# A change to a kernel

A Trainium2 kernel in Tile. Each change is traced through the code before it is run; then its result is given, and at the end why.

## The inputs

From the reference program:

~~~python
D_MODEL = 2048
BATCH = 1
SEQ = 256
DEPTH = 1
ATTN_WIDTH = D_MODEL // 2
RWKV_WIDTH = D_MODEL - ATTN_WIDTH
ATTN_HEAD_DIM = 64
ATTN_HEADS = ATTN_WIDTH // (2 * ATTN_HEAD_DIM)
RWKV_HEAD_SIZE = 64
RWKV_HEADS = RWKV_WIDTH // RWKV_HEAD_SIZE
DECAY_LORA = 64
ICLR_LORA = 64
GATE_LORA = 160
D_FF = 5632
Q_BLOCK = 128
LN_EPS = 1e-5
ATTN_NORM_EPS = 1e-5
GN_EPS = 64e-5
ATTN_COLS = 3 * ATTN_WIDTH
RWKV_COLS = 3 * RWKV_WIDTH + DECAY_LORA + ICLR_LORA + GATE_LORA
IN_COLS = ATTN_COLS + RWKV_COLS
kernel_name = "hymba_diffattn_rwkv7_macaron_deepnorm"
~~~

The reference program's inputs, by name, type and shape:

~~~text
x: float32 [1, 256, 2048]
ffn1_w_gate: float32 [1, 2048, 5632]
ffn1_w_up: float32 [1, 2048, 5632]
ffn1_w_down: float32 [1, 5632, 2048]
ln1_g: float32 [1, 2048]
ln1_b: float32 [1, 2048]
w_in: float32 [1, 2048, 6432]
lambda_q1: float32 [1, 64]
lambda_k1: float32 [1, 64]
lambda_q2: float32 [1, 64]
lambda_k2: float32 [1, 64]
attn_norm_g: float32 [1, 128]
rwkv_mu: float32 [1, 3360]
rwkv_w0: float32 [1, 1024]
rwkv_w2: float32 [1, 64, 1024]
rwkv_a0: float32 [1, 1024]
rwkv_a2: float32 [1, 64, 1024]
rwkv_g2: float32 [1, 160, 1024]
rwkv_k_k: float32 [1, 1024]
rwkv_k_a: float32 [1, 1024]
rwkv_r_k: float32 [1, 16, 64]
rwkv_gn_g: float32 [1, 1024]
rwkv_gn_b: float32 [1, 1024]
w_out: float32 [1, 2048, 2048]
ln2_g: float32 [1, 2048]
ln2_b: float32 [1, 2048]
ffn2_w_gate: float32 [1, 2048, 5632]
ffn2_w_up: float32 [1, 2048, 5632]
ffn2_w_down: float32 [1, 5632, 2048]
ln3_g: float32 [1, 2048]
ln3_b: float32 [1, 2048]
~~~

## The kernel

This version passes the check below. Parts that the changes do not touch are left out, as marked.

~~~python
import math
from contextlib import ExitStack
import numpy as np
import concourse.bass as bass
import concourse.tile as tile
from concourse import mybir
from concourse.masks import make_identity
F32 = mybir.dt.float32
F32R = mybir.dt.float32r
AF = mybir.ActivationFunctionType
ALU = mybir.AluOpType
AX = mybir.AxisListType
P = 128
D = 2048
S = 256
DFF = 5632
NB = 512
AW = 1024
NH = 8
ALPHA = 2.0 ** 0.25
LN_EPS = 1e-5
ATTN_EPS = 1e-5
GN_EPS = 64e-5
LAMBDA_INIT = 0.8 - 0.6 * math.exp(-0.3 * 0)
LDEC = math.exp(-0.5)
SCALE = 64 ** -0.5
LAG = {"ffn": 4, "mix": 2}
NW = {"ffn": 7, "mix": 5}
NRAW = 3
BANKS = {"tr": ("at", 2), "sm": ("sm", 2), "pr": ("pr", 1), "at": ("at", 2)}
BG = 1.6
AT = 0.5
def build(tc, A, out):
    nc = tc.nc
    ctx = ExitStack()
    cp = ctx.enter_context(tc.tile_pool(name="cp", bufs=1))
    sp = ctx.enter_context(tc.tile_pool(name="sp", bufs=2))
    hp = ctx.enter_context(tc.tile_pool(name="hp", bufs=1))
    xp = ctx.enter_context(tc.tile_pool(name="xp", bufs=1))
    wp = ctx.enter_context(tc.tile_pool(name="wp", bufs=1))
    dp = ctx.enter_context(tc.tile_pool(name="dp", bufs=1, space=bass.MemoryType.DRAM))
    pa = ctx.enter_context(tc.tile_pool(name="pa", bufs=3, space=bass.MemoryType.PSUM))
    hp.tile([P, 4 * (S + 2)], F32, tag="H3", name="h3")
    HT = {"lw": "H0", "T1": "H1", "T2": "H2", "k": "H4"}
    uid = [0]
    def nm(s):
        uid[0] += 1
        return f"{s}_{uid[0]}"
    V, SC, G, T = nc.vector, nc.scalar, nc.gpsimd, nc.tensor
    ident = cp.tile([P, P], F32, tag="ident", name="ident")
    make_identity(nc, ident)
    neghalf = cp.tile([P, 1], F32, tag="neghalf", name="neghalf")
    V.memset(neghalf, -0.5)
    xs = [dp.tile([P, D], F32, tag=f"xs{t}", name=f"xs{t}") for t in range(2)]
    xT = {}
    tr_bank = []
    def transpose_split(src, tt, q, store, on_dve=False):
        tr = tr_bank[-1]()
        for j in range(4):
            T.transpose(tr[:, j, :], src[:, j * P:(j + 1) * P], ident)
        split(tr, store, tt, q, on_dve)
    def split(src, store, tt, q, on_dve=False):
        hi = xp.tile([P, 4, P], F32R, tag=f"xh{tt}{q}", name=nm("xh"))
        lo = xp.tile([P, 4, P], F32R, tag=f"xl{tt}{q}", name=nm("xl"))
        (V.tensor_copy if on_dve else SC.copy)(out=hi, in_=src)
        V.tensor_tensor(out=lo, in0=src, in1=hi.bitcast(F32), op=ALU.subtract)
        store[(tt, q)] = (hi, lo)
    def x_lhs(tt, k):
        hi, lo = xT[(tt, k // 4)]
        return hi[:, k % 4, :], lo[:, k % 4, :]
    class Stream:
        def __init__(self):
            self.pend = []
            self.acc = {}
            self.bg = []
            self.credit = {}
            self.hooks = {}
            self.step = 0
            self.slot = 0
        def phase(self, name, pool):
            assert not self.pend
            self.name, self.pool, self.slot = name, pool, 0
        def mm(self, st, tt):
            blk, ki, n, wh, wl = st
            if ki == 0:
                self.acc[tt] = pa.tile([P, NB], F32, tag="acc", name=nm("acc"))
            acc = self.acc[tt]
            ks, w = blk["ks"], blk["w"]
            last = len(ks) - 1
            for j in range(n):
                hi, lo = blk["lhs"](tt, ks[ki + j][1])
                a = acc[:, :w]
                T.matmul(a, hi, wh[:, j, :w], start=(ki + j == 0), stop=False)
                T.matmul(a, hi, wl[:, j, :w], start=False, stop=False)
                T.matmul(a, lo, wh[:, j, :w], start=False, stop=(ki + j == last))
            if ki + n > last:
                blk["done"](tt, acc)
        def block(self, src, c0, w, ks, lhs, done):
            blk = dict(ks=ks, w=w, lhs=lhs, done=done)
            for ki in range(0, len(ks), 2):
                for f in self.hooks.get(self.step, ()):
                    f()
                self.step += 1
                n = 2
                r0 = ks[ki][0]
                raw = wp.tile([P, n, NB], F32, tag="raw", name=nm("raw"), bufs=NRAW)
                pool = wp if self.slot < NW["mix"] else self.pool
                wh, wl = (pool.tile([P, n, NB], F32R, tag=f"{t}{self.slot}", name=nm(t)) for t in ("wh", "wl"))
                self.slot = (self.slot + 1) % NW[self.name]
                g = 1 if self.step == 1 else n
                for k in range(0, n, g):
                    c = slice(k, k + g)
                    nc.sync.dma_start(out=raw[:, c, :w], in_=src[(r0 + k) * P:(r0 + k + g) * P, c0:c0 + w].rearrange("(k p) n -> p k n", p=P))
                for k in range(0, n, g):
                    c = slice(k, k + g)
                    SC.copy(out=wh[:, c, :w], in_=raw[:, c, :w])
                    V.tensor_tensor(out=wl[:, c, :w], in0=raw[:, c, :w], in1=wh[:, c, :w].bitcast(F32), op=ALU.subtract)
                st = (blk, ki, n, wh, wl)
                self.mm(st, 0)
                self.pend.append(st)
                if len(self.pend) > max(0, min(LAG[self.name], self.step // 4 - 1)):
                    self.mm(self.pend.pop(0), 1)
                self.run_bg()
        def flush(self):
            while self.pend:
                self.mm(self.pend.pop(0), 1)
        def spawn(self, gen, rate):
            self.bg.append(gen)
            self.credit[gen] = [0.0, rate]
        def run_bg(self):
            for g in list(self.bg):
                c = self.credit[g]
                c[0] = min(c[0], 0.0) + c[1]
                while c[0] > 0 and g in self.bg:
                    try:
                        cost = next(g)
                    except StopIteration:
                        self.bg.remove(g)
                        break
                    if cost is None:
                        break
                    c[0] -= cost
        def advance(self, g):
            try:
                return next(g) is not None
            except StopIteration:
                self.bg.remove(g)
                return True
        def drain(self, gens):
            while any(g in self.bg for g in gens):
                if not any([self.advance(g) for g in gens if g in self.bg]):
                    assert any([self.advance(g) for g in self.bg if g not in gens])
    stream = Stream()
    KX = [(k, k) for k in range(16)]
    def ln_tail(tt, y, st, gt, bt, last):
        mv = sp.tile([P, 2], F32, tag="mv", name=nm("mv"))
        V.bn_aggr(out=mv, in_=st)
        ve = sp.tile([P, 1], F32, tag="ve", name=nm("ve"))
        V.tensor_scalar(out=ve, in0=mv[:, 1:2], scalar1=LN_EPS, scalar2=None, op0=ALU.add)
        rs = sp.tile([P, 1], F32, tag="rs", name=nm("rs"))
        G.tensor_tensor(out=rs, in0=ve, in1=neghalf, op=ALU.pow)
        for q in range(4):
            c = slice(q * NB, (q + 1) * NB)
            yq = y[q]
            V.scalar_tensor_tensor(out=yq, in0=yq, scalar=mv[:, 0:1], in1=gt[:, c], op0=ALU.subtract, op1=ALU.mult)
            V.scalar_tensor_tensor(out=yq, in0=yq, scalar=rs, in1=bt[:, c], op0=ALU.mult, op1=ALU.add)
            if last:
                nc.sync.dma_start(out=out[tt * P:(tt + 1) * P, c], in_=yq)
            else:
                transpose_split(yq, tt, q, xT)
                nc.scalar.dma_start(out=xs[tt][:, c], in_=yq)
    def load_gb(pool, g, b, tg, tb, after=None):
        gt = (hp if tg == "J1" else pool).tile([P, D], F32, tag=tg, name=nm("lng"))
        bt = pool.tile([P, D], F32, tag=tb, name=nm("lnb"))
        if after is not None:
            G.tensor_copy(out=gt[:, 0:1], in_=after)
            G.tensor_copy(out=bt[:, 0:1], in_=after)
        nc.gpsimd.dma_start(out=gt, in_=g.to_broadcast([P, D]))
        nc.gpsimd.dma_start(out=bt, in_=b.to_broadcast([P, D]))
        return gt, bt
    def ffn(fp, wg, wu, wd, lg, lb, res, last, extra=None):
        y = [fp.tile([P, D], F32, tag=f"y{t}", name=nm("y")) for t in range(2)]
        st = [sp.tile([P, 4, 6], F32, tag=f"st{t}", name=nm("st"), bufs=1) for t in range(2)]
        gb = []
        j0 = 0
        for half, nj in enumerate((6, 5)):
            hT = {}
            sg = {}
            def gate_done(tt, acc):
                s = fp.tile([P, NB], F32, tag="sg", name=nm("sg"), bufs=2)
                SC.activation(out=s, in_=acc, func=AF.Silu)
                sg[tt] = s
            def up_done(tt, acc, j):
                h = fp.tile([P, NB], F32, tag="h", name=nm("h"), bufs=2)
                V.scalar_tensor_tensor(out=h, in0=sg[tt], scalar=0.5, in1=acc, op0=ALU.mult, op1=ALU.mult)
                tr = tr_bank[-1]()
                for i in range(4):
                    T.transpose(tr[:, i, :], h[:, i * P:(i + 1) * P], ident)
                if j < 3:
                    if tt == 0:
                        hT[j] = hp.tile([P, 4, 4, P], F32R, tag=f"J{j}", name=nm("hh"))
                    hi, lo = hT[j][:, 2 * tt], hT[j][:, 2 * tt + 1]
                else:
                    n = 3 * tt + j - 3
                    o = 8 if n == 3 else 0
                    hl = hp.tile([P, o + 8 * P], F32R, tag=f"H{n}", name=nm("hh"))
                    hi, lo = [hl[:, o + c:o + c + NB].rearrange("p (a b) -> p a b", a=4) for c in (0, NB)]
                SC.copy(out=hi, in_=tr)
                V.tensor_tensor(out=lo, in0=tr, in1=hi.bitcast(F32), op=ALU.subtract)
                hT[(tt, j)] = (hi, lo)
            for j in range(nj):
                c0 = (j0 + j) * NB
                stream.block(wg, c0, NB, KX, x_lhs, gate_done)
                stream.block(wu, c0, NB, KX, x_lhs, lambda tt, acc, j=j: up_done(tt, acc, j))
            def h_lhs(tt, k, hT=hT):
                hi, lo = hT[(tt, k // 4)]
                return hi[:, k % 4, :], lo[:, k % 4, :]
            if half == 0 and extra is not None:
                extra(hT[(0, 0)][0][:, 0, 0:1].bitcast(F32))
            if half == 1:
                gb = load_gb(fp, lg, lb, "lng", "lnb", hT[(0, 0)][0][:, 0, 0:1].bitcast(F32))
            def down_done(tt, acc, n, half=half, hT=hT):
                c = slice(n * NB, (n + 1) * NB)
                if half == 0:
                    rc = fp.tile([P, NB], F32, tag="rc", name=nm("rc"), bufs=2)
                    G.tensor_copy(out=rc[:, 0:1], in_=hT[(0, 0)][0][:, 0, 0:1].bitcast(F32))
                    nc.scalar.dma_start(out=rc, in_=res[tt][:, c])
                    V.scalar_tensor_tensor(out=y[tt][:, c], in0=rc, scalar=ALPHA, in1=acc, op0=ALU.mult, op1=ALU.add)
                else:
                    V.tensor_tensor(out=y[tt][:, c], in0=y[tt][:, c], in1=acc, op=ALU.add)
                    V.bn_stats(out=st[tt][:, n, :], in_=y[tt][:, c])
                    if n == 3:
                        ln_tail(tt, [y[tt][:, i * NB:(i + 1) * NB] for i in range(4)], st[tt], gb[0], gb[1], last)
            for n in range(4):
                ks = [(j0 * 4 + k, k) for k in range(nj * 4)]
                stream.block(wd, n * NB, NB, ks, h_lhs, lambda tt, acc, n=n, f=down_done: f(tt, acc, n))
            j0 += nj
    def mixer_consts(fp, after):
        sc = sp.tile([P, 1], F32, tag="sc", name="sc", bufs=1)
        with tc.issue_after(G.tensor_copy(out=sc, in_=after).ins):
            return mixer_tables(fp)
    def mixer_tables(fp):
        c = {}
        vr = fp.tile([96, P], F32, tag="vr", name="vr")
        V.memset(vr, 0.0)
        def rows(r, ap):
            n = ap.shape[-1] // P
            nc.gpsimd.dma_start(out=vr[r:r + n, :], in_=ap.rearrange("(r c) -> r c", c=P))
        mu = A["rwkv_mu"][0]
        rows(0, mu[0:3072])
        for i, k in enumerate(("rwkv_w0", "rwkv_a0", "rwkv_k_k", "rwkv_k_a")):
            rows(24 + 8 * i, A[k][0])
        nc.gpsimd.dma_start(out=vr[56:64, :], in_=A["rwkv_r_k"][0].rearrange("(r e) n -> r (e n)", e=2))
        rows(64, A["rwkv_gn_g"][0])
        rows(72, A["rwkv_gn_b"][0])
        rows(80, mu[3072:3328])
        nc.gpsimd.dma_start(out=vr[82:83, 0:32], in_=mu[3328:3360].rearrange("(r c) -> r c", r=1))
        rows(83, A["attn_norm_g"][0])
        vt = tr_bank[-1]()
        T.transpose(vt[:, 0, :96], vr, ident[:96, :96])
        vB = cp.tile([P, 96], F32, tag="vB", name="vB")
        V.tensor_copy(out=vB, in_=vt[:, 0, :96])
        om = cp.tile([P, 83], F32, tag="om", name="om")
        V.tensor_scalar(out=om, in0=vB[:, 0:83], scalar1=-1.0, scalar2=1.0, op0=ALU.mult, op1=ALU.add)
        c["om"] = om
        ge = cp.tile([P, 1], F32, tag="ge", name="ge")
        V.memset(ge, GN_EPS)
        c["ge"] = ge
        ng = cp.tile([P, 1], F32, tag="ng", name="ng")
        V.tensor_scalar(out=ng, in0=vB[:, 83:84], scalar1=1.0 - LAMBDA_INIT, scalar2=None, op0=ALU.mult)
        for k in ("maskq", "bones", "dist", "smask"):
            a = A[k]
            c[k] = cp.tile(list(a.shape), F32, tag=k, name=k)
            nc.gpsimd.dma_start(out=c[k], in_=a)
        lq = fp.tile([P, 4, 64], F32, tag="lq", name="lq")
        for i, k in enumerate(("lambda_q1", "lambda_k1", "lambda_q2", "lambda_k2")):
            nc.gpsimd.dma_start(out=lq[:, i, :], in_=A[k].to_broadcast([P, 64]))
        lp = fp.tile([P, 2, 64], F32, tag="lp", name="lp")
        V.tensor_tensor(out=lp, in0=lq[:, 0:4:2, :], in1=lq[:, 1:4:2, :], op=ALU.mult)
        ls = cp.tile([P, 2], F32, tag="ls", name="ls")
        V.tensor_reduce(out=ls, in_=lp, axis=AX.X, op=ALU.add)
        c["ls"] = ls
        c["vB"], c["ng"] = vB, ng
        return c
    def mix(mp, pq, C):
        vB, om = C["vB"], C["om"]
        def bank(tag, shape=(P, NB)):
            return pq.tile(list(shape), F32, tag=BANKS[tag][0], name=nm(tag), bufs=BANKS[tag][1])
# ... lines 289 to 292 left out
        neglam = cp.tile([P, 1], F32, tag="neglam", name="neglam")
        le = cp.tile([P, 2], F32, tag="le", name="le")
        SC.activation(out=le, in_=C["ls"], func=AF.Exp)
        V.tensor_tensor(out=neglam, in0=le[:, 1:2], in1=le[:, 0:1], op=ALU.subtract)
        V.tensor_scalar(out=neglam, in0=neglam, scalar1=-LAMBDA_INIT, scalar2=None, op0=ALU.add)
        def chan_major(acc, tt, widths, dst):
            tot = sum(widths)
            tm = mp.tile([P, NB], F32, tag="tm", name=nm("tm"), bufs=2)
            SC.copy(out=tm[:, :tot], in_=acc[:, :tot])
            tr = bank("tr", (P, 4, P))
            o = 0
            for i, w in enumerate(widths):
                T.transpose(tr[:w, i, :], tm[:, o:o + w], ident)
                o += w
            dst(tr)
        def shift(praw, i, mi, dst, n=P):
            df = mp.tile([P, S], F32, tag="itmp", name=nm("df"))
            SC.activation(out=df[:n], in_=praw[:n, i, 0:S], func=AF.Copy, scale=vB[:n, mi:mi + 1])
            x1 = praw[:n, i, 1:S + 1]
            d = df[:n]
            if len(dst.shape) == 3:
                x1 = x1.rearrange("p (c t) -> p c t", c=4)
                d = d.rearrange("p (c t) -> p c t", c=4)
            V.scalar_tensor_tensor(out=dst, in0=x1, scalar=om[:n, mi:mi + 1], in1=d, op0=ALU.mult, op1=ALU.add)
        def lora_done(tt, acc):
            if tt == 0:
                pr = hp.tile([P, 4, S + 1], F32, tag="J1", name=nm("praw"))
                V.memset(pr[:, :, 0:1], 0.0)
                lora["raw"] = pr
            pr = lora["raw"]
            def dst(tr):
                c = slice(1 + tt * P, 1 + (tt + 1) * P)
                V.tensor_copy(out=pr[:, 0:2, c], in_=tr[:, 0:2, :])
                V.tensor_copy(out=pr[0:32, 2, c], in_=tr[0:32, 2, :])
            chan_major(acc, tt, [P, P, 32], dst)
            if tt == 1:
                tw = mp.tile([P, S], F32, tag="tw", name="tw")
                g1 = mp.tile([P, S], F32, tag="gs1", name="gs1")
                g2 = mp.tile([32, S], F32, tag="gs2", name="gs2")
# ... lines 332 to 340 left out
        qq = hp.tile([P, 2, 4, S], F32, tag="J2", name="qq")
        Qt = mp.tile([P, 16 * S], F32, tag="Q", name="Q")
        Q = Qt.rearrange("p (a c e t) -> p a c e t", a=4, c=4, e=2)
        class Group:
            def __init__(self, g):
                self.AR = (hp, mp)[g].tile([P, 4, 4, 2, 64], F32, tag=("J0", "ARd")[g], name=nm("AR"))
                self.BK = mp.tile([P, 4, 4, 3, 64], F32, tag=("BKc", "BKd")[g], name=nm("BK"))
                self.vp = mp.tile([P, 4, 64 + S], F32, tag=("vv", "vvd")[g], name=nm("vv"))
                self.vv = self.vp[:, :, 64:]
                V.memset(self.vp[:, :, 0:64], 0.0)
                self.al, self.rh = self.AR[:, :, :, 0, :], self.AR[:, :, :, 1, :]
                self.be, self.ka, self.av = (self.BK[:, :, :, i, :] for i in range(3))
                self.tl = hp.tile([P, 4, S], F32, tag=HT["T2"], name=nm("tl")) if g == 0 else mp.tile([P, 4, S], F32, tag="tl", name=nm("tl"))
                self.cum = hp.tile([P, 4, S], F32, tag=HT["T1"], name=nm("cum")) if g == 0 else qq[:, 1]
        def rwkv_start(g, prev=None):
            gr = Group(g)
            st = {"prev": prev, "group": gr}
            if prev is not None:
                prev["next"] = st
            st["gen"] = rwkv_group(g, st)
            stream.spawn(st["gen"], BG)
            return st
        def rwkv_cols(g, st):
            gr = st["group"]
            def done(tt, acc, i):
                if tt == 0:
                    pr = hp.tile([P, 4, S + 1], F32, tag="J1" if g == 0 and i == 2 else "H3", name=nm("praw"))
                    V.memset(pr[:, :, 0:1], 0.0)
                    st["raw"] = pr
                pr = st["raw"]
                chan_major(acc, tt, [P] * 4, lambda tr: SC.copy(out=pr[:, :, 1 + tt * P:1 + (tt + 1) * P], in_=tr))
                if tt == 1:
                    for p in range(4):
                        d = (gr.rh[:, p], gr.ka[:, p], gr.vv[:, p, :])[i]
                        shift(pr, p, 8 * i + 4 * g + p, d)
                    st["rkv"[i]] = True
                    if i == 2:
                        st["gen2"] = rwkv_values(g, st)
                        stream.spawn(st["gen2"], BG)
            for i in (1, 0, 2):
                stream.block(w_in, R0 + i * AW + g * NB, NB, KX, x_lhs, lambda tt, acc, i=i: done(tt, acc, i))
        def col(i, g, p):
            k = 24 + 8 * i + 4 * g + p
            return vB[:, k:k + 1]
        def v4(t):
            return t.rearrange("p a (c t) -> p a c t", c=4)
        def t4(tag):
            return hp.tile([P, 4, S], F32, tag=HT[tag], name=nm(tag))
        def merge(x):
            return x.rearrange("p a c t -> p (a c) t")
        def rwkv_values(g, st):
# ... lines 392 to 395 left out
            SV = hp.tile([P, 4, 4, 2, 64], F32, tag="J1", name=nm("SV"))
# ... lines 397 to 416 left out
        def rwkv_group(g, st):
# ... lines 418 to 468 left out
            PC = mp.tile([P, 4, 4], F32, tag="PC", name=nm("PC"), bufs=2)
# ... lines 470 to 493 left out
            dU = dp.tile([64, 32, 32], F32, tag="dU", name=nm("dU"))
            dY = dp.tile([64, 32, 32], F32, tag="dY", name=nm("dY"))
            dYT = dp.tile([32, 32, 32], F32, tag="dYT", name=nm("dYT"))
# ... lines 497 to 501 left out
            U = hp.tile([64, 32, 32], F32, tag=HT["T1"], name=nm("U"))
            nc.scalar.dma_start(out=U, in_=dU)
            Y = hp.tile([64, 32, 32], F32, tag=HT["T2"], name=nm("Y"))
# ... lines 505 to 507 left out
            for j in range(31, 0, -1):
                tmp = mp.tile([64, 256], F32, tag="Rs", name=nm("itmp"))
# ... lines 510 to 520 left out
            SV = st["SV"]
            TT = hp.tile([P, 16, 64], F32, tag=HT["lw"], name=nm("TT"))
# ... lines 523 to 525 left out
            YT = hp.tile([P, 16, 32], F32, tag=HT["T1"], name=nm("YT"))
            PT = hp.tile([P, 16, 32], F32, tag=HT["T2"], name=nm("PT"))
# ... lines 528 to 550 left out
            BT = [hp.tile([P, 8, 2, 64], F32, tag=HT[f"T{i + 1}"], name=nm("BT")) for i in range(2)]
# ... lines 552 to 563 left out
            for c in range(4):
# ... lines 565 to 569 left out
                Rs = mp.tile([P, 4, 64], F32, tag="Rs", name=nm("Rs"))
# ... lines 571 to 580 left out
                if c < 3:
# ... lines 582 to 585 left out
                    Sn = mp.tile([P, 4, 64], F32, tag="St", name=nm("St"), bufs=2)
# ... lines 587 to 613 left out
            gt = (hp, mp)[g].tile([P, 2, NB], F32, tag=("J0", "ARd")[g], name=nm("g2"))
# ... lines 615 to 646 left out
            o = (hp, mp)[g].tile([P, 4, S], F32, tag=("H3", "vvd")[g], name=nm("og"))
# ... lines 648 to 660 left out
        def attn_cols(g):
            st = {"q": qq[:, g],
                  "k": hp.tile([P, 4, S], F32, tag=HT["k"], name=nm("k"))}
            vj = hp.tile([P, 2, NB], F32, tag="H5", name=nm("v"))
            vt = [vj[:, t] for t in range(2)]
            st["v"] = vt
            def vdone(tt, acc):
                SC.copy(out=vt[tt], in_=acc)
            def qkdone(tt, acc, n):
                chan_major(acc, tt, [P] * 4, lambda tr: SC.copy(out=st[n][:, :, tt * P:(tt + 1) * P], in_=tr))
                if n == "q" and tt == 1:
                    st["left"] = 2
                    st["gens"] = [attn_heads(g, st, (i, i + 2)) for i in range(2)]
                    for x in st["gens"]:
                        stream.spawn(x, AT)
# ... lines 676 to 679 left out
        def attn_heads(g, st, heads):
            q, k, vt = st["q"], st["k"], st["v"]
            W = 3 * P
            spans = [slice(0, P), slice(P, W)]
            for h in heads:
                slope = 2.0 ** (-8.0 * (4 * g + h + 1) / NH)
                s = mp.tile([P, 2, W], F32, tag="s", name=nm("s"), bufs=2)
                mx = mp.tile([P, 2, 2], F32, tag="mx", name=nm("mx"), bufs=2)
                sm = mp.tile([P, 2, 2], F32, tag="ssum", name=nm("ssum"), bufs=2)
                rr = mp.tile([P, 2, 2], F32, tag="rr", name=nm("rr"), bufs=2)
# ... lines 690 to 707 left out
                for qb in range(2):
                    V.tensor_scalar(out=s[:, 0, spans[qb]], in0=s[:, 0, spans[qb]], scalar1=rr[:, qb, 0:1], scalar2=None, op0=ALU.mult)
                    V.scalar_tensor_tensor(out=s[:, 0, spans[qb]], in0=s[:, 1, spans[qb]], scalar=rr[:, qb, 1:2],
                                           in1=s[:, 0, spans[qb]], op0=ALU.mult, op1=ALU.add)
                yield 0.6
                tr = bank("at", (P, 4, P))
                for b in range(3):
                    T.transpose(tr[:, b, :], s[:, 0, b * P:(b + 1) * P], ident)
                pT = mp.tile([P, 3, P], F32, tag="pT", name=nm("pT"))
                SC.copy(out=pT, in_=tr[:, 0:3, :])
                yield 0.6
                po = bank("at", (P, 2, P))
                hc = slice(h * P, (h + 1) * P)
                T.matmul(po[:, 0, :], pT[:, 0, :], vt[0][:, hc], start=True, stop=True)
                T.matmul(po[:, 1, :], pT[:, 1, :], vt[0][:, hc], start=True, stop=False)
                T.matmul(po[:, 1, :], pT[:, 2, :], vt[1][:, hc], start=False, stop=True)
                ot = mp.tile([P, 2, P], F32, tag="ot", name=nm("ot"), bufs=2)
                ss = mp.tile([P, 2, 2], F32, tag="ss", name=nm("ss"), bufs=2)
                vr = mp.tile([P, 2, 2], F32, tag="vr", name=nm("vr"), bufs=2)
                fl = mp.tile([P, 2, 2], F32, tag="fl", name=nm("fl"), bufs=2)
                rs = mp.tile([P, 2, 2], F32, tag="ars", name=nm("ars"), bufs=2)
                for qb in range(2):
                    SC.activation(out=ot[:, qb, :], in_=po[:, qb, :], func=AF.Square, scale=2.0 ** -70, accum_out=ss[:, 1, qb:qb + 1])
                V.tensor_scalar(out=ot, in0=po, scalar1=1e18, scalar2=-1e18, op0=ALU.min, op1=ALU.max)
                for qb in range(2):
                    SC.activation(out=ot[:, qb, :], in_=ot[:, qb, :], func=AF.Square, accum_out=ss[:, 0, qb:qb + 1])
                yield 0.6
                V.tensor_scalar(out=vr[:, 0], in0=ss[:, 0], scalar1=1.0 / P, scalar2=ATTN_EPS, op0=ALU.mult, op1=ALU.add)
                V.tensor_scalar(out=vr[:, 1], in0=ss[:, 1], scalar1=1.0 / P, scalar2=1e-30, op0=ALU.mult, op1=ALU.max)
                G.tensor_tensor(out=rs, in0=vr, in1=neghalf[:, :, None].to_broadcast([P, 2, 2]), op=ALU.pow)
                V.tensor_scalar(out=fl[:, 0], in0=vr[:, 0], scalar1=1e30, scalar2=None, op0=ALU.is_le)
                V.tensor_scalar(out=fl[:, 1], in0=ss[:, 1], scalar1=2.0 ** -12, scalar2=2.0 ** -70, op0=ALU.is_lt, op1=ALU.mult)
                V.scalar_tensor_tensor(out=fl[:, 1], in0=vr[:, 0], scalar=1e30, in1=fl[:, 1], op0=ALU.is_gt, op1=ALU.mult)
                V.tensor_tensor(out=rs, in0=rs, in1=fl, op=ALU.mult)
                V.tensor_tensor(out=rs[:, 0], in0=rs[:, 0], in1=rs[:, 1], op=ALU.add)
                for qb in range(2):
                    V.tensor_scalar(out=ot[:, qb, :], in0=po[:, qb, :], scalar1=rs[:, 0, qb:qb + 1], scalar2=None, op0=ALU.mult)
                yield 0.6
                tr = bank("at", (P, 4, P))
                for qb in range(2):
                    T.transpose(tr[:, qb, :], ot[:, qb, :], ident)
                V.tensor_scalar(out=q[:, h, :], in0=tr[:, 0:2, :].rearrange("p a b -> p (a b)"), scalar1=C["ng"], scalar2=None, op0=ALU.mult)
                yield 0.6
            st["left"] -= 1
            if st["left"] == 0:
                res[g] = q
        def gens(*sts):
            return [g for st in sts for g in [st.get("gen"), st.get("gen2")] + st.get("gens", []) if g is not None]
        r1 = rwkv_start(0)
        rwkv_cols(0, r1)
        r2 = rwkv_start(1, r1)
        a1 = attn_cols(0)
        rwkv_cols(1, r2)
        stream.drain(gens(a1))
        a2 = attn_cols(1)
        stream.flush()
        oT = {}
        def ready(q):
            stream.drain(gens((a1, a2, r1, r2)[q]))
            for tt in range(2):
                split(res[q][:, :, tt * P:(tt + 1) * P], oT, tt, q)
        def o_lhs(tt, k):
            hi, lo = oT[(tt, k // 4)]
            return hi[:, k % 4, :], lo[:, k % 4, :]
        st = [sp.tile([P, 4, 6], F32, tag=f"st{t}", name=nm("st"), bufs=1) for t in range(2)]
        gb = []
        parts = [(0, 2), (1,), (3,)]
        rot = [0]
        def mix_bank():
            rot[0] += 1
            return bank(("sm", "at")[rot[0] % 2], (P, 4, P))
        tr_bank.append(mix_bank)
        def o_done(tt, acc, n, i):
            c = slice(n * NB, (n + 1) * NB)
            if i == 0:
                rc = mp.tile([P, NB], F32, tag="tm", name=nm("rc"), bufs=2)
                nc.scalar.dma_start(out=rc, in_=xs[tt][:, c])
                V.scalar_tensor_tensor(out=y[tt][n], in0=rc, scalar=ALPHA, in1=acc, op0=ALU.mult, op1=ALU.add)
            else:
                V.tensor_tensor(out=y[tt][n], in0=y[tt][n], in1=acc, op=ALU.add)
            if i == len(parts) - 1:
                V.bn_stats(out=st[tt][:, n, :], in_=y[tt][n])
                if n == 3:
                    ln_tail(tt, y[tt], st[tt], gb[0], gb[1], False)
        for i, qs in enumerate(parts):
            for q in qs:
                ready(q)
            if i == 0:
                yt = [hp.tile([P, 4, NB], F32, tag="J0", name=nm("y")), mp.tile([P, 4, NB], F32, tag="BKc", name=nm("y"))]
                y = [[yt[n // 2][:, 2 * (n % 2) + t, :] for n in range(4)] for t in range(2)]
            if 3 in qs:
                gb.extend(load_gb(mp, A["ln2_g"], A["ln2_b"], "J1", "Q"))
            ks = [(4 * q + j, 4 * q + j) for q in qs for j in range(4)]
            for n in range(4):
                stream.block(A["w_out"][0], n * NB, NB, ks, o_lhs, lambda tt, acc, n=n, i=i: o_done(tt, acc, n, i))
    def ffn_bank(pool):
        return lambda: pool.tile([P, 4, P], F32, tag="tr", name=nm("tr"))
    with tc.tile_pool(name="fp1", bufs=1) as fp, tc.tile_pool(name="pt1", bufs=4, space=bass.MemoryType.PSUM) as pt:
        tr_bank.append(ffn_bank(pt))
        stream.phase("ffn", fp)
        xc = [fp.tile([P, D], F32, tag=f"y{tt}", name=nm("xc")) for tt in range(2)]
        def load_x(tt, q):
            c = slice(q * NB, (q + 1) * NB)
            nc.sync.dma_start(out=xc[tt][:, c], in_=A["x"][0, tt * P:(tt + 1) * P, c])
            transpose_split(xc[tt][:, c], tt, q, xT, tt == 0 and q < 2)
        for q in range(4):
            stream.hooks[2 * q] = [lambda q=q, t=t: load_x(t, q) for t in range(2)]
        xr = [A["x"][0, t * P:(t + 1) * P, :] for t in range(2)]
        C = {}
        ffn(fp, A["ffn1_w_gate"][0], A["ffn1_w_up"][0], A["ffn1_w_down"][0], A["ln1_g"], A["ln1_b"], xr, False,
            lambda after: C.update(mixer_consts(fp, after)))
        stream.flush()
    with tc.tile_pool(name="mp", bufs=1) as mp, tc.tile_pool(name="pq", bufs=1, space=bass.MemoryType.PSUM) as pq:
        stream.phase("mix", mp)
        mix(mp, pq, C)
        stream.flush()
    with tc.tile_pool(name="fp2", bufs=1) as fp, tc.tile_pool(name="pt2", bufs=4, space=bass.MemoryType.PSUM) as pt:
        tr_bank.append(ffn_bank(pt))
        stream.phase("ffn", fp)
        ffn(fp, A["ffn2_w_gate"][0], A["ffn2_w_up"][0], A["ffn2_w_down"][0], A["ln3_g"], A["ln3_b"], xs, True)
        stream.flush()
    ctx.close()
_INS = ["x", "ffn1_w_gate", "ffn1_w_up", "ffn1_w_down", "ln1_g", "ln1_b", "w_in", "lambda_q1", "lambda_k1",
        "lambda_q2", "lambda_k2", "attn_norm_g", "rwkv_mu", "rwkv_w0", "rwkv_w2", "rwkv_a0", "rwkv_a2", "rwkv_g2",
        "rwkv_k_k", "rwkv_k_a", "rwkv_r_k", "rwkv_gn_g", "rwkv_gn_b", "w_out", "ln2_g", "ln2_b",
        "ffn2_w_gate", "ffn2_w_up", "ffn2_w_down", "ln3_g", "ln3_b"]
def constants():
    i = np.arange(P)
    s, t = i[:, None] % 64, i[None, :] % 64
    maskq = np.where(i[None, :] < 64, s < t, s <= t).astype(np.float32)
    bones = (i[:, None] // 64 == i[None, :] // 64).astype(np.float32)
    m = np.concatenate([np.arange(P), np.arange(S) - P])
    dist = (i[:, None] - m[None, :]).astype(np.float32)
    dist = np.where(dist >= 0, dist, np.float32(1e36)).astype(np.float32)
    smask = np.broadcast_to((np.arange(S) % 64 != 0).astype(np.float32), (P, S))
    return {"maskq": maskq, "bones": bones, "dist": dist, "smask": np.ascontiguousarray(smask)}
def kernel(**inputs):
    import concourse.bacc as bacc
    from concourse.bass_utils import run_bass_kernel_spmd
    nc = bacc.Bacc("TRN2", target_bir_lowering=False, num_devices=1, dynamic_dma_scratch_size=2048)
    arrays, args = {}, {}
    data = {n: inputs[n] for n in _INS}
    data.update(constants())
    for n, a in data.items():
        a = np.ascontiguousarray(a)
        arrays[f"in_{n}_dram"] = a
        args[n] = nc.dram_tensor(f"in_{n}_dram", a.shape, mybir.dt.from_np(a.dtype), kind="ExternalInput").ap()
    out = nc.dram_tensor("out_0_dram", (1, S, D), F32, kind="ExternalOutput").ap()
    with tile.TileContext(nc, schedule_with_timeline_sim=True) as tc:
        build(tc, args, out[0])
    r = run_bass_kernel_spmd(nc, [arrays], core_ids=[0])
    return r.results[0]["out_0_dram"]
~~~

## The check

Each version is built for the chip and then run in the instruction-level simulator with its race detector on. The run must end, and the outputs must be finite and agree with the reference within bounds. A version can fail by a data race, a semaphore race, a deadlock, NaN or inf, wrong values, a read of memory that it has not written, or a refusal by the build. The simulator fills memory that was never written with NaN and refuses most reads of bytes that still belong to an earlier tile. Tile gives a tile its slot at its first write; tiles of one tag take their slots in the order in which the code first writes them, while other ready work may be reordered; a deadlock over slots is found when the kernel is built.

## Change 1, to the kernel above

~~~diff
--- before.py
+++ after.py
@@ -24,9 +24,11 @@
 LAMBDA_INIT = 0.8 - 0.6 * math.exp(-0.3 * 0)
 LDEC = math.exp(-0.5)
 SCALE = 64 ** -0.5
-LAG = {"ffn": 4, "mix": 2}
-NW = {"ffn": 7, "mix": 5}
-NRAW = 3
+LAG = {"ffn": 1, "mix": 2}
+NW = {"ffn": 4, "mix": 5}
+NRAW = {"ffn": 8, "mix": 3}
+WIDE = {"ffn": 3, "mix": 2}
+NACC = {"ffn": 6, "mix": 3}
 BANKS = {"tr": ("at", 2), "sm": ("sm", 2), "pr": ("pr", 1), "at": ("at", 2)}
 BG = 1.6
 AT = 0.5
@@ -37,9 +39,8 @@
     sp = ctx.enter_context(tc.tile_pool(name="sp", bufs=2))
     hp = ctx.enter_context(tc.tile_pool(name="hp", bufs=1))
     xp = ctx.enter_context(tc.tile_pool(name="xp", bufs=1))
-    wp = ctx.enter_context(tc.tile_pool(name="wp", bufs=1))
     dp = ctx.enter_context(tc.tile_pool(name="dp", bufs=1, space=bass.MemoryType.DRAM))
-    pa = ctx.enter_context(tc.tile_pool(name="pa", bufs=3, space=bass.MemoryType.PSUM))
+    pa = ctx.enter_context(tc.tile_pool(name="pa", bufs=1, space=bass.MemoryType.PSUM))
     hp.tile([P, 4 * (S + 2)], F32, tag="H3", name="h3")
     HT = {"lw": "H0", "T1": "H1", "T2": "H2", "k": "H4"}
     uid = [0]
@@ -77,50 +78,99 @@
             self.hooks = {}
             self.step = 0
             self.slot = 0
-        def phase(self, name, pool):
+        def phase(self, name, pool, banks=None):
             assert not self.pend
-            self.name, self.pool, self.slot = name, pool, 0
+            self.name, self.pool, self.banks, self.slot, self.rot = name, pool, banks, 0, 0
+            self.wide = WIDE[name]
+        def bank(self):
+            i = self.rot
+            self.rot = (self.rot + 1) % NACC[self.name]
+            return (pa if i < 3 else self.banks).tile([P, NB], F32, tag=f"acc{i}", name=nm("acc"))
+        def load(self, src, r0, n, c0, w=NB, g=None):
+            raw = self.pool.tile([P, self.wide, NB], F32, tag="raw", name=nm("raw"), bufs=NRAW[self.name])
+            for k in range(0, n, g or n):
+                m = g or n
+                nc.sync.dma_start(out=raw[:, k:k + m, :w], in_=src[(r0 + k) * P:(r0 + k + m) * P, c0:c0 + w].rearrange("(k p) n -> p k n", p=P))
+            return raw
+        def halves(self, raw, n, w=NB, g=None):
+            wh, wl = (self.pool.tile([P, self.wide, NB], F32R, tag=f"{t}{self.slot}", name=nm(t)) for t in ("wh", "wl"))
+            self.slot = (self.slot + 1) % NW[self.name]
+            for k in range(0, n, g or n):
+                c = slice(k, k + (g or n))
+                SC.copy(out=wh[:, c, :w], in_=raw[:, c, :w])
+                V.tensor_tensor(out=wl[:, c, :w], in0=raw[:, c, :w], in1=wh[:, c, :w].bitcast(F32), op=ALU.subtract)
+            return wh, wl
+        def product(self, acc, lhs, n, wh, wl, first, last, w=NB):
+            a = acc[:, :w]
+            for j in range(n):
+                hi, lo = lhs(j)
+                T.matmul(a, hi, wh[:, j, :w], start=first and j == 0, stop=False, skip_group_check=True)
+                T.matmul(a, hi, wl[:, j, :w], start=False, stop=False, skip_group_check=True)
+                T.matmul(a, lo, wh[:, j, :w], start=False, stop=last and j == n - 1, skip_group_check=True)
         def mm(self, st, tt):
             blk, ki, n, wh, wl = st
+            ks = blk["ks"]
             if ki == 0:
-                self.acc[tt] = pa.tile([P, NB], F32, tag="acc", name=nm("acc"))
-            acc = self.acc[tt]
-            ks, w = blk["ks"], blk["w"]
-            last = len(ks) - 1
-            for j in range(n):
-                hi, lo = blk["lhs"](tt, ks[ki + j][1])
-                a = acc[:, :w]
-                T.matmul(a, hi, wh[:, j, :w], start=(ki + j == 0), stop=False)
-                T.matmul(a, hi, wl[:, j, :w], start=False, stop=False)
-                T.matmul(a, lo, wh[:, j, :w], start=False, stop=(ki + j == last))
-            if ki + n > last:
-                blk["done"](tt, acc)
-        def block(self, src, c0, w, ks, lhs, done):
+                self.acc[tt] = self.bank()
+            last = ki + n == len(ks)
+            self.product(self.acc[tt], lambda j: blk["lhs"](tt, ks[ki + j][1]), n, wh, wl, ki == 0, last, blk["w"])
+            if last:
+                blk["done"](tt, self.acc[tt])
+        def block(self, src, c0, w, ks, lhs, done, wide=None):
             blk = dict(ks=ks, w=w, lhs=lhs, done=done)
-            for ki in range(0, len(ks), 2):
+            wide = wide or self.wide
+            ki = 0
+            while ki < len(ks):
+                left = len(ks) - ki
+                n = wide if left % wide == 0 or left > 2 * wide else min(2, left)
                 for f in self.hooks.get(self.step, ()):
                     f()
                 self.step += 1
-                n = 2
-                r0 = ks[ki][0]
-                raw = wp.tile([P, n, NB], F32, tag="raw", name=nm("raw"), bufs=NRAW)
-                pool = wp if self.slot < NW["mix"] else self.pool
-                wh, wl = (pool.tile([P, n, NB], F32R, tag=f"{t}{self.slot}", name=nm(t)) for t in ("wh", "wl"))
-                self.slot = (self.slot + 1) % NW[self.name]
-                g = 1 if self.step == 1 else n
-                for k in range(0, n, g):
-                    c = slice(k, k + g)
-                    nc.sync.dma_start(out=raw[:, c, :w], in_=src[(r0 + k) * P:(r0 + k + g) * P, c0:c0 + w].rearrange("(k p) n -> p k n", p=P))
-                for k in range(0, n, g):
-                    c = slice(k, k + g)
-                    SC.copy(out=wh[:, c, :w], in_=raw[:, c, :w])
-                    V.tensor_tensor(out=wl[:, c, :w], in0=raw[:, c, :w], in1=wh[:, c, :w].bitcast(F32), op=ALU.subtract)
-                st = (blk, ki, n, wh, wl)
+                g = 1 if self.step == 1 else None
+                raw = self.load(src, ks[ki][0], n, c0, w, g)
+                st = (blk, ki, n) + self.halves(raw, n, w, g)
                 self.mm(st, 0)
                 self.pend.append(st)
                 if len(self.pend) > max(0, min(LAG[self.name], self.step // 4 - 1)):
                     self.mm(self.pend.pop(0), 1)
                 self.run_bg()
+                ki += n
+        def two_blocks(self, srcs, c0, x, comb, done):
+            self.flush()
+            s0, s1 = srcs
+            a, z, u, w, v = (self.bank() for i in range(5))
+            A11, A12, A21, A22 = ((lambda j, t=t, k=k: x(t, k + j)) for t in range(2) for k in (0, 3))
+            r11 = self.load(s0, 0, 3, c0)
+            self.product(a, A11, 3, *self.halves(r11, 3), True, False)
+            r12 = self.load(s1, 0, 3, c0)
+            V.tensor_tensor(out=r11, in0=r12, in1=r11, op=ALU.subtract)
+            self.product(z, comb(0), 3, *self.halves(r11, 3), True, True)
+            SC.copy(out=u, in_=a)
+            r22 = self.load(s1, 3, 3, c0)
+            V.tensor_tensor(out=r12, in0=r22, in1=r12, op=ALU.subtract)
+            V.tensor_tensor(out=r11, in0=r22, in1=r11, op=ALU.subtract)
+            self.product(u, comb(1), 3, *self.halves(r11, 3), False, False)
+            s5 = self.pool.tile([P, NB], F32, tag="s5", name=nm("s5"))
+            SC.copy(out=s5, in_=z)
+            SC.copy(out=w, in_=u)
+            r21 = self.load(s0, 3, 3, c0)
+            self.product(a, A12, 3, *self.halves(r21, 3), False, False)
+            V.tensor_tensor(out=u, in0=u, in1=s5, op=ALU.add)
+            self.product(w, comb(2), 3, *self.halves(r12, 3), False, False)
+            V.tensor_tensor(out=v, in0=w, in1=s5, op=ALU.add)
+            self.product(u, comb(3), 3, *self.halves(r22, 3), False, False)
+            V.tensor_tensor(out=r11, in0=r21, in1=r11, op=ALU.subtract)
+            rest = [(6, 3), (9, 3), (12, 2), (14, 2)]
+            for i, (src, banks) in enumerate(((s0, (a, w)), (s1, (u, v)))):
+                for k, n in rest:
+                    raw = self.load(src, k, n, c0)
+                    h = self.halves(raw, n)
+                    for t in range(2):
+                        if i == 0 and k == 6 and t == 1:
+                            self.product(w, A22, 3, *self.halves(r11, 3), False, False)
+                        self.product(banks[t], lambda j: x(t, k + j), n, *h, False, k == 14)
+                        if k == 14:
+                            done(i, t, banks[t])
         def flush(self):
             while self.pend:
                 self.mm(self.pend.pop(0), 1)
@@ -162,27 +212,48 @@
         for q in range(4):
             c = slice(q * NB, (q + 1) * NB)
             yq = y[q]
-            V.scalar_tensor_tensor(out=yq, in0=yq, scalar=mv[:, 0:1], in1=gt[:, c], op0=ALU.subtract, op1=ALU.mult)
-            V.scalar_tensor_tensor(out=yq, in0=yq, scalar=rs, in1=bt[:, c], op0=ALU.mult, op1=ALU.add)
+            V.scalar_tensor_tensor(out=yq, in0=yq, scalar=mv[:, 0:1], in1=gt[q], op0=ALU.subtract, op1=ALU.mult)
+            V.scalar_tensor_tensor(out=yq, in0=yq, scalar=rs, in1=bt[q], op0=ALU.mult, op1=ALU.add)
             if last:
                 nc.sync.dma_start(out=out[tt * P:(tt + 1) * P, c], in_=yq)
             else:
                 transpose_split(yq, tt, q, xT)
                 nc.scalar.dma_start(out=xs[tt][:, c], in_=yq)
-    def load_gb(pool, g, b, tg, tb, after=None):
-        gt = (hp if tg == "J1" else pool).tile([P, D], F32, tag=tg, name=nm("lng"))
+    def load_gb(pool, g, b, tg, tb):
+        gt = hp.tile([P, D], F32, tag=tg, name=nm("lng"))
         bt = pool.tile([P, D], F32, tag=tb, name=nm("lnb"))
-        if after is not None:
-            G.tensor_copy(out=gt[:, 0:1], in_=after)
-            G.tensor_copy(out=bt[:, 0:1], in_=after)
         nc.gpsimd.dma_start(out=gt, in_=g.to_broadcast([P, D]))
         nc.gpsimd.dma_start(out=bt, in_=b.to_broadcast([P, D]))
-        return gt, bt
+        return [[t[:, q * NB:(q + 1) * NB] for q in range(4)] for t in (gt, bt)]
+    def load_gb_over_x(g, b):
+        gb = [[], []]
+        for q in range(4):
+            for i, (t, a) in enumerate((("xh", g), ("xl", b))):
+                o = xp.tile([P, NB], F32, tag=f"{t}1{q}", name=nm("lngb"))
+                nc.gpsimd.dma_start(out=o, in_=a[:, q * NB:(q + 1) * NB].to_broadcast([P, NB]))
+                gb[i].append(o)
+        return gb
     def ffn(fp, wg, wu, wd, lg, lb, res, last, extra=None):
-        y = [fp.tile([P, D], F32, tag=f"y{t}", name=nm("y")) for t in range(2)]
+        y = []
         st = [sp.tile([P, 4, 6], F32, tag=f"st{t}", name=nm("st"), bufs=1) for t in range(2)]
         gb = []
         j0 = 0
+        def combinations():
+            raws = [fp.tile([P, 2, 6, P], F32, tag=f"y{i}", name=nm("xs")) for i in range(2)]
+            xr, sr = raws[0], raws[1].rearrange("p a b c -> p (a b) c").rearrange("p (s k) c -> p s k c", s=4)
+            for t in range(2):
+                for q, n in ((0, 4), (1, 2)):
+                    hi, lo = xT[(t, q)]
+                    V.tensor_tensor(out=xr[:, t, 4 * q:4 * q + n], in0=hi[:, :n].bitcast(F32), in1=lo[:, :n].bitcast(F32), op=ALU.add)
+            x11, x12, x21, x22 = (xr[:, t, 3 * i:3 * i + 3] for t in range(2) for i in range(2))
+            V.tensor_tensor(out=sr[:, 0], in0=x21, in1=x22, op=ALU.add)
+            V.tensor_tensor(out=sr[:, 1], in0=sr[:, 0], in1=x11, op=ALU.subtract)
+            V.tensor_tensor(out=sr[:, 2], in0=x11, in1=x21, op=ALU.subtract)
+            V.tensor_tensor(out=sr[:, 3], in0=x12, in1=sr[:, 1], op=ALU.subtract)
+            sh, sl = (fp.tile([P, 4, 3, P], F32R, tag=t, name=nm(t)) for t in ("xsh", "xsl"))
+            SC.copy(out=sh, in_=sr)
+            V.tensor_tensor(out=sl, in0=sr, in1=sh.bitcast(F32), op=ALU.subtract)
+            return lambda i: lambda j: (sh[:, i, j, :], sl[:, i, j, :])
         for half, nj in enumerate((6, 5)):
             hT = {}
             sg = {}
@@ -210,19 +281,26 @@
                 hT[(tt, j)] = (hi, lo)
             for j in range(nj):
                 c0 = (j0 + j) * NB
-                stream.block(wg, c0, NB, KX, x_lhs, gate_done)
-                stream.block(wu, c0, NB, KX, x_lhs, lambda tt, acc, j=j: up_done(tt, acc, j))
+                if j0 + j == 0:
+                    stream.block(wg, c0, NB, KX, x_lhs, gate_done, 2)
+                    comb = combinations()
+                    stream.block(wu, c0, NB, KX, x_lhs, lambda tt, acc, j=j: up_done(tt, acc, j))
+                    stream.flush()
+                else:
+                    stream.two_blocks((wg, wu), c0, x_lhs, comb, lambda i, tt, acc, j=j: up_done(tt, acc, j) if i else gate_done(tt, acc))
             def h_lhs(tt, k, hT=hT):
                 hi, lo = hT[(tt, k // 4)]
                 return hi[:, k % 4, :], lo[:, k % 4, :]
+            if half == 0:
+                y.extend(fp.tile([P, D], F32, tag=f"y{t}", name=nm("y")) for t in range(2))
             if half == 0 and extra is not None:
                 extra(hT[(0, 0)][0][:, 0, 0:1].bitcast(F32))
             if half == 1:
-                gb = load_gb(fp, lg, lb, "lng", "lnb", hT[(0, 0)][0][:, 0, 0:1].bitcast(F32))
+                gb = load_gb_over_x(lg, lb)
             def down_done(tt, acc, n, half=half, hT=hT):
                 c = slice(n * NB, (n + 1) * NB)
                 if half == 0:
-                    rc = fp.tile([P, NB], F32, tag="rc", name=nm("rc"), bufs=2)
+                    rc = fp.tile([P, NB], F32, tag="sg", name=nm("rc"), bufs=2)
                     G.tensor_copy(out=rc[:, 0:1], in_=hT[(0, 0)][0][:, 0, 0:1].bitcast(F32))
                     nc.scalar.dma_start(out=rc, in_=res[tt][:, c])
                     V.scalar_tensor_tensor(out=y[tt][:, c], in0=rc, scalar=ALPHA, in1=acc, op0=ALU.mult, op1=ALU.add)
@@ -801,10 +879,10 @@
             for n in range(4):
                 stream.block(A["w_out"][0], n * NB, NB, ks, o_lhs, lambda tt, acc, n=n, i=i: o_done(tt, acc, n, i))
     def ffn_bank(pool):
-        return lambda: pool.tile([P, 4, P], F32, tag="tr", name=nm("tr"))
-    with tc.tile_pool(name="fp1", bufs=1) as fp, tc.tile_pool(name="pt1", bufs=4, space=bass.MemoryType.PSUM) as pt:
+        return lambda: pool.tile([P, 4, P], F32, tag="tr", name=nm("tr"), bufs=2)
+    with tc.tile_pool(name="fp1", bufs=1, reuse_waits="tile") as fp, tc.tile_pool(name="pt1", bufs=1, space=bass.MemoryType.PSUM, reuse_waits="tile") as pt:
         tr_bank.append(ffn_bank(pt))
-        stream.phase("ffn", fp)
+        stream.phase("ffn", fp, pt)
         xc = [fp.tile([P, D], F32, tag=f"y{tt}", name=nm("xc")) for tt in range(2)]
         def load_x(tt, q):
             c = slice(q * NB, (q + 1) * NB)
@@ -817,13 +895,13 @@
         ffn(fp, A["ffn1_w_gate"][0], A["ffn1_w_up"][0], A["ffn1_w_down"][0], A["ln1_g"], A["ln1_b"], xr, False,
             lambda after: C.update(mixer_consts(fp, after)))
         stream.flush()
-    with tc.tile_pool(name="mp", bufs=1) as mp, tc.tile_pool(name="pq", bufs=1, space=bass.MemoryType.PSUM) as pq:
+    with tc.tile_pool(name="mp", bufs=1, reuse_waits="tile") as mp, tc.tile_pool(name="pq", bufs=1, space=bass.MemoryType.PSUM, reuse_waits="tile") as pq:
         stream.phase("mix", mp)
         mix(mp, pq, C)
         stream.flush()
-    with tc.tile_pool(name="fp2", bufs=1) as fp, tc.tile_pool(name="pt2", bufs=4, space=bass.MemoryType.PSUM) as pt:
+    with tc.tile_pool(name="fp2", bufs=1, reuse_waits="tile") as fp, tc.tile_pool(name="pt2", bufs=1, space=bass.MemoryType.PSUM, reuse_waits="tile") as pt:
         tr_bank.append(ffn_bank(pt))
-        stream.phase("ffn", fp)
+        stream.phase("ffn", fp, pt)
         ffn(fp, A["ffn2_w_gate"][0], A["ffn2_w_up"][0], A["ffn2_w_down"][0], A["ln3_g"], A["ln3_b"], xs, True)
         stream.flush()
     ctx.close()
~~~

### Trace

1. The hunks in order.
 - Constants: ffn `LAG` 1, `NW` 4, `NRAW` 8, `WIDE` 3, `NACC` 6. Mix keeps 2, 5, 3, with width 2 and 3 accumulators.
 - `wp` goes. `raw`, `wh*` and `wl*` move into the phase's pool. `pa` becomes tags `acc0..2`; `acc3..5` come from `pt`.
 - `Stream` is split into `bank`, `load`, `halves`, `product`; `block` takes variable widths.
 - New `two_blocks`: gate and up together, seven products on k-tiles 0..5, plain products on 6..15.
 - `ln_tail` indexes `gt[q]`, `bt[q]`. `load_gb_over_x` puts gain and bias in tags `xh1q`, `xl1q`.
 - `ffn`: `combinations()` uses tags `y0`, `y1`, then `xsh`, `xsl`. `y` is made later, and `rc` uses tag `sg`.
 - Pools: `tr` bufs 2, with `reuse_waits="tile"`.

2. PSUM space. In ffn: pa 3, `acc3..5` 3, `tr` 2, so 8 banks. In mix: pa 3, at 2, sm 2, pr 1, so 8. There `rot` runs mod 3, so `self.banks=None` is never used. Exactly full.

3. SBUF in ffn, bytes per partition.
 - fp: y 16384, raw 8·6144=49152, wh/wl 8·6144=49152, s5 2048, xsh+xsl 12288, sg 4096, h 4096, vr+lq+lp 2048; sum 139264.
 - hp: J 24576, H 5·4096+4128=24608; sum 49184.
 - xp: 32768.
 - cp, padded to 32: 512+32+384+352+32+32+512+512+1536+1024+32 (ls)+32+32=5024.
 - sp: 192+192+32=416.
 - Total 226656. The limit is about 227,200 (229376 less the 2048 of `dynamic_dma_scratch_size`), so about 500 bytes remain. Further `cp` tiles in left-out lines cannot be counted. In mix the weight bytes are those of the old `wp` (12288+40960), merely moved into `mp`.

4. Is the algebra right? B11=r11, B12=r12 (s1), B21=r21, B22=r22.
 - `a`=A11·B11=P1. r11 becomes T1=B12−B11, and z=S1·T1=P5.
 - u=P1. r12 becomes T3=B22−B12, and r11 becomes T2=B22−T1. u += S2·T2 gives U2, and w=U2.
 - a += A12·B21, which is C11. u += s5 gives U4. w += S3·T3 gives U3. v=w+P5, which is C22.
 - u += S4·B22, which is C12. r11=B21−T2=−T4, and w += A22·(−T4), which is C21.
 - `sr` holds S1=x21+x22, S2=S1−x11, S3=x11−x21, S4=x12−S2. They agree.
 - s0 goes to `(a, w)` and s1 to `(u, v)`, the two row tiles of gate and of up. Correct.

5. Do u, w and v accumulate, though ScalarE or VectorE writes them and every matmul on them has `start=False`? The Trainium skill's PSUM page says such a write leaves the bits alone, and the next matmul adds only where a bit is already set.
 - First pair: the gate blocks take acc0, acc1 and the up blocks acc2, acc3, each with start over all 512 columns and 128 partitions.
 - First `two_blocks`: a=4, z=5 (both with start), u=0, w=1, v=2. All bits set.
 - Second, rot=3: a=3, z=4, u=5 (the previous z), w=0, v=1. Set.
 - Third, rot=2: a=2, z=3, u=4, w=5, v=0. All six were written by now.
 - Down blocks use start with w=512, which sets every column again.
 - ffn2: mix may have left a narrower group in acc0..2, clearing other columns. But ffn2's first pair starts acc0..3 in full and a, z start acc4, acc5, as in ffn1. The bits hold on every use.

6. `SC.copy(out=u, in_=a)` reads `a` in mid-group; the same page allows a synchronised read, and Tile orders same-bank pairs of engines. Each VectorE add takes one PSUM input (`u` or `w`) plus `s5` in SBUF, which is legal. Outputs to PSUM are fp32.

7. Slots within `two_blocks`. Loads: r11, r12, r22, r21, then eight more, over 8 buffers. r11's last reader is the `halves(r11, 3)` at i=0, k=6, t=1, after load 5 and before load 9. r12 is long done by then. For wh/wl (4 slots), the only overlap is `h` at k=6 held across the halves of r11, two slots. `s5` is dead before the next call. In-place `out=r11` writes follow the halves that read the old value, on tracked tiles. No cycle appears.

8. Block widths. 16 tiles: 3,3,3,3,2,2. 24: eight 3s. 20: five 3s, then left 5 gives 2, then 3. Mix width 2 on even counts; part (0,2) has tiles 0..3 and 8..11, and no pair crosses the break. `rest` covers 6..8, 9..11, 12..13, 14..15. Stop falls at k=14, where `done` is called.

9. Hooks. The first gate block passes width 2, so steps 0..7 meet hooks 0, 2, 4, 6, and step s uses quarter s//2. `combinations()` comes after that, when `xT` for q 0 and 1 exists for both rows. It sums 4+2 tiles into xr[:, t, 0:6], all written before being read. Tag order for y0: xc, raws, y. `y.extend` follows the last `comb` construction, and `sh`, `sl` are separate tiles.

10. Is `xT` row 1 still wanted when `load_gb_over_x` overwrites it? It runs in half 1 after the last `two_blocks`, whose products were all issued on the page before it; `h_lhs` then uses hT. In `ln_tail`, of the `xT` tiles tt=0 writes only xh0q and xl0q. For tt=1, gt[q] and bt[q] are read just before `transpose_split` makes the new xh1q. Tile's release waits for all accessors, so that closes too. In mix, `load_gb` returns two lists of four, matching `gt[q]`.

11. Late closures. `two_blocks` flushes the half-0 down block's tt=1 in half 1; `down_done` binds `half` and `hT` by default argument, so the residual branch is right. `rc` on tag `sg` has the same shape, and its tiles come after the half's last silu tile is read. gate_done(0), gate_done(1) precede both up_done calls, fitting bufs=2.

12. Mix accumulators: tag rotation mod 3 instead of three free buffers. For 4-tile parts: tt0 B0→0, tt0 B1→1, tt1 B0→2, tt0 B2→0 (B0 finished), tt1 B1→1 (tt0 B1 finished). No wait on a later tile.

13. Precision: every combination is split anew into hi and lo with three matmuls, so only fp32-size rounding grows. The Trainium skill does not say what `skip_group_check` does.

14. Weighing: no printed line yields a fault. Riskiest is accumulation onto engine-written u, w, v, closed by the first pair going through `stream.block` with `start` on acc0..3 and by a, z starting acc4, acc5. Second is the SBUF margin of about 500 bytes. The forecast is a pass.

Verdict before the run: it passes the check (chance of passing: 80 in 100).

### Result

The version passed the check. It also gave the right result on a Trainium2 chip.

## Why change 1 passed

A near version deadlocked:

~~~text
DeadlockException: Deadlock detected!
Tile lngb_755_4386 (needed by I-4387, InstDMACopy from kernel.py::232) is waiting for a slot of tag 'xh10' of pool 'xp' (bufs=1); all of that tag's slots are held by xh_9_108.
Tile lngb_756_4388 (needed by I-4389, InstDMACopy from kernel.py::232) is waiting for a slot of tag 'xl10' of pool 'xp' (bufs=1); all of that tag's slots are held by xl_10_109.
Tile lngb_757_4390 (needed by I-4391, InstDMACopy from kernel.py::232) is waiting for a slot of tag 'xh11' of pool 'xp' (bufs=1); all of that tag's slots are held by xh_23_169.
[cut]
~~~

From that version to this one:

~~~diff
--- before.py
+++ after.py
@@ -137,4 +137,5 @@
                 ki += n
         def two_blocks(self, srcs, c0, x, comb, done):
+            self.flush()
             s0, s1 = srcs
             a, z, u, w, v = (self.bank() for i in range(5))
~~~

The printed waits are on row 1's `xT` slots, which `load_gb_over_x` reuses; they are the end of the chain, not its start. Tags `xh1q` and `xl1q` have one buffer each, and the old `xh`/`xl` tile is released only after all its accessors.

`stream.block` leaves a pending step for row 1 (`LAG` 1 in ffn). At the end of half 0 the last down block leaves its tt=1 step in `pend`. `two_blocks` itself never pops `pend`; only `block` and `flush` do. Without `self.flush()`, half 1's five `two_blocks` calls would rotate through the accumulator tags and the `wh`/`wl` slots while that old step still held its accumulator and weight slots. Its matmuls and `down_done` would come later in the code than the tiles taking those slots. Standing later in the code is not enough by itself, for ready work may be reordered. But `down_done` of that step needs `rc` on tag `sg`, and tiles of one tag are first written in code order, so this `rc` comes after all of half 1's silu tiles. By the rotation the step holds `acc0`, which the second `two_blocks` of half 1 takes as `a`. The silu tiles wait for that product, the product for `acc0`, and `acc0` for the `rc` behind the silu tiles.

The near version's message shows the end of this chain: `lngb_755_4386` waits for `xh10`, held by `xh_9_108`, whose readers in half 1 could not finish. The two versions differ only in `self.flush()`, so that line prevents it. The message is cut before any accumulator or `sg` tile, so this closing of the cycle is read from the code, not shown. The rule comes from the message and from the code's order of first writes.

The trace in hindsight. Steps 7 and 11 come nearest. Step 11 names the flush of the half-0 down block's tt=1, but for which `half` and `hT` are bound; it notes that `rc` comes after the half's last silu tile, without saying that only the flush puts it before the next half's. Step 7 counts slots inside one call and never asks what a pending step would hold. Step 10 argues that row 1's readers are issued earlier, without naming the flush that lets them finish.

Step 12 is incomplete: with `LAG` 2 its order holds for blocks of two steps, where tt1 B0 begins after tt0 B1 begins. It leaves out part (0, 2), with eight tiles in four steps, and the blocks over `KX`, with sixteen tiles in eight steps. The pass settles the SBUF margin and the doubt about left-out `cp` tiles.

To carry over. When a new routine takes slots from the same single-buffer tags as a pipelined one, check that the pipelined routine's pending step is issued before the new routine takes them.
